# Norm statistics and the tail of the last FFN: reciprocal root spread by PE transposes, wider sums in the one-half norms, earlier square-root table load, reordered output transposes

A Trainium2 kernel in raw Bass, reviewed for correctness before it was run.

## The reference

~~~python
import math
import jax, jax.numpy as jnp
from jax import lax
import numpy as np
D_MODEL = 1024
BATCH = 1
SEQ = 256
DEPTH = 2
GRID_W = 64
CTX_LEN = 256
N_HEADS = 8
N_KV_HEADS = 2
HEAD_DIM = 64
GROUP = N_HEADS // N_KV_HEADS
ATTN_W = N_HEADS * HEAD_DIM
KV_W = N_KV_HEADS * HEAD_DIM
CONV_W = D_MODEL // 2
CONV_K = 3
WINDOW = 128
BLOCK = 128
D_FF = 2816
ROPE_THETA = 10000.0
EPS = 1e-6
N_MOD = 9
NEG_INF = -1e30
PROJ_SIZES = (ATTN_W, KV_W, KV_W, CONV_W, CONV_W, CONV_W, D_MODEL, D_MODEL)
PROJ_W = ATTN_W + 2 * KV_W + 3 * CONV_W + 2 * D_MODEL
kernel_name = 'hybrid_dit_gqa_sink_shortconv_macaron'
def _split_points(sizes):
    return [int(s) for s in np.cumsum(sizes)[:-1]]
def rmsnorm(x, w):
    xf = x.astype(jnp.float32)
    y = xf * lax.rsqrt(jnp.mean(xf * xf, axis=-1, keepdims=True) + EPS)
    return (y * w.astype(jnp.float32)).astype(x.dtype)
def modulate(h, shift, scale):
    return h * (1 + scale) + shift
def swiglu(h, wi, wo):
    a, g = jnp.split(h @ wi, 2, axis=-1)
    return (jax.nn.silu(g) * a) @ wo
def axial_rope_tables(n_rows):
    row = jnp.broadcast_to(jnp.arange(n_rows)[:, None], (n_rows, GRID_W)).reshape(-1)
    col = jnp.broadcast_to(jnp.arange(GRID_W)[None, :], (n_rows, GRID_W)).reshape(-1)
    n_freq = HEAD_DIM // 4
    inv = ROPE_THETA ** (-jnp.arange(n_freq, dtype=jnp.float32) / n_freq)
    ang_r = row.astype(jnp.float32)[:, None] * inv
    ang_c = col.astype(jnp.float32)[:, None] * inv
    return (jnp.cos(ang_r)[:, None, :], jnp.sin(ang_r)[:, None, :],
            jnp.cos(ang_c)[:, None, :], jnp.sin(ang_c)[:, None, :])
def _rot_half(y, cos, sin):
    y1, y2 = jnp.split(y, 2, axis=-1)
    return jnp.concatenate([y1 * cos - y2 * sin, y2 * cos + y1 * sin], axis=-1)
def apply_axial_rope(t, tables):
    cos_r, sin_r, cos_c, sin_c = tables
    tr, tc = jnp.split(t.astype(jnp.float32), 2, axis=-1)
    out = jnp.concatenate([_rot_half(tr, cos_r, sin_r), _rot_half(tc, cos_c, sin_c)], axis=-1)
    return out.astype(t.dtype)
def _sink_logits(sink, lead_shape, n_q):
    s = sink.astype(jnp.float32).reshape(N_KV_HEADS, GROUP)[:, :, None, None]
    return jnp.broadcast_to(s, tuple(lead_shape) + (N_KV_HEADS, GROUP, n_q, 1))
def windowed_attention_with_context(q, k, v, kc, vc, sink):
    B, S = q.shape[0], q.shape[1]
    nb = S // BLOCK
    L = kc.shape[1]
    scale = HEAD_DIM ** -0.5
    qb = q.reshape(B, nb, BLOCK, N_KV_HEADS, GROUP, HEAD_DIM)
    pad = ((0, 0), (BLOCK, BLOCK), (0, 0), (0, 0))
    kp = jnp.pad(k, pad).reshape(B, nb + 2, BLOCK, N_KV_HEADS, HEAD_DIM)
    vp = jnp.pad(v, pad).reshape(B, nb + 2, BLOCK, N_KV_HEADS, HEAD_DIM)
    kw = jnp.concatenate([kp[:, :-2], kp[:, 1:-1], kp[:, 2:]], axis=2)
    vw = jnp.concatenate([vp[:, :-2], vp[:, 1:-1], vp[:, 2:]], axis=2)
    s_loc = jnp.einsum('bnqkgd,bnjkd->bnkgqj', qb, kw, preferred_element_type=jnp.float32) * scale
    s_ctx = jnp.einsum('bnqkgd,bjkd->bnkgqj', qb, kc, preferred_element_type=jnp.float32) * scale
    blk = jnp.arange(nb)[:, None, None]
    qpos = blk * BLOCK + jnp.arange(BLOCK)[None, :, None]
    kpos = (blk - 1) * BLOCK + jnp.arange(3 * BLOCK)[None, None, :]
    valid = (jnp.abs(kpos - qpos) <= WINDOW) & (kpos >= 0) & (kpos < S)
    s_loc = jnp.where(valid[None, :, None, None], s_loc, NEG_INF)
    logits = jnp.concatenate([s_ctx, s_loc, _sink_logits(sink, (B, nb), BLOCK)], axis=-1)
    p = jax.nn.softmax(logits, axis=-1).astype(v.dtype)
    p_ctx, p_loc = p[..., :L], p[..., L:L + 3 * BLOCK]
    o = (jnp.einsum('bnkgqj,bjkd->bnqkgd', p_ctx, vc)
         + jnp.einsum('bnkgqj,bnjkd->bnqkgd', p_loc, vw))
    return o.reshape(B, S, ATTN_W)
def context_attention(qc, kc, vc, sink):
    B, L = qc.shape[0], qc.shape[1]
    qg = qc.reshape(B, L, N_KV_HEADS, GROUP, HEAD_DIM)
    s = jnp.einsum('bqkgd,bjkd->bkgqj', qg, kc, preferred_element_type=jnp.float32) * (HEAD_DIM ** -0.5)
    logits = jnp.concatenate([s, _sink_logits(sink, (B,), L)], axis=-1)
    p = jax.nn.softmax(logits, axis=-1)[..., :L].astype(vc.dtype)
    return jnp.einsum('bkgqj,bjkd->bqkgd', p, vc).reshape(B, L, ATTN_W)
def short_conv(u, w):
    up = jnp.pad(u, ((0, 0), (1, 1), (0, 0)))
    return up[:, :-2] * w[0] + up[:, 1:-1] * w[1] + up[:, 2:] * w[2]
def gated_merge(o_attn, y_conv, ga, gb, w_oa, w_ob, w_out):
    m = jax.nn.sigmoid(ga) * (o_attn @ w_oa) + jax.nn.sigmoid(gb) * (y_conv @ w_ob)
    return m @ w_out
def trunk_layer(x, xc, c_act, cc_act, tables, w_ada, b_ada, norm_w, ffn1_wi, ffn1_wo, w_in,
                conv_w, sink, w_oa, w_ob, w_out, ffn2_wi, ffn2_wo, last):
    B, S = x.shape[0], x.shape[1]
    L = xc.shape[1]
    mod = (c_act @ w_ada + b_ada).reshape(B, N_MOD, 1, D_MODEL)
    modc = (cc_act @ w_ada + b_ada).reshape(N_MOD, D_MODEL)
    x = x + 0.5 * mod[:, 2] * swiglu(modulate(rmsnorm(x, norm_w[0]), mod[:, 0], mod[:, 1]), ffn1_wi, ffn1_wo)
    xc = xc + 0.5 * modc[2] * swiglu(modulate(rmsnorm(xc, norm_w[0]), modc[0], modc[1]), ffn1_wi, ffn1_wo)
    splits = _split_points(PROJ_SIZES)
    h = modulate(rmsnorm(x, norm_w[1]), mod[:, 3], mod[:, 4])
    hc = modulate(rmsnorm(xc, norm_w[1]), modc[3], modc[4])
    zq, zk, zv, zb, zc, zu, zga, zgb = jnp.split(h @ w_in, splits, axis=-1)
    if last:
        ck, cv = jnp.split(hc @ w_in[:, ATTN_W:ATTN_W + 2 * KV_W], 2, axis=-1)
    else:
        cq, ck, cv, cb, cc, cu, cga, cgb = jnp.split(hc @ w_in, splits, axis=-1)
    kc = ck.reshape(B, L, N_KV_HEADS, HEAD_DIM)
    vc = cv.reshape(B, L, N_KV_HEADS, HEAD_DIM)
    q = apply_axial_rope(zq.reshape(B, S, N_HEADS, HEAD_DIM), tables)
    k = apply_axial_rope(zk.reshape(B, S, N_KV_HEADS, HEAD_DIM), tables)
    v = zv.reshape(B, S, N_KV_HEADS, HEAD_DIM)
    o_attn = windowed_attention_with_context(q, k, v, kc, vc, sink)
    y_conv = zb * short_conv(zc * zu, conv_w)
    x = x + mod[:, 5] * gated_merge(o_attn, y_conv, zga, zgb, w_oa, w_ob, w_out)
    x = x + 0.5 * mod[:, 8] * swiglu(modulate(rmsnorm(x, norm_w[2]), mod[:, 6], mod[:, 7]), ffn2_wi, ffn2_wo)
    if not last:
        oc_attn = context_attention(cq.reshape(B, L, N_HEADS, HEAD_DIM), kc, vc, sink)
        yc_conv = cb * short_conv(cc * cu, conv_w)
        xc = xc + modc[5] * gated_merge(oc_attn, yc_conv, cga, cgb, w_oa, w_ob, w_out)
        xc = xc + 0.5 * modc[8] * swiglu(modulate(rmsnorm(xc, norm_w[2]), modc[6], modc[7]), ffn2_wi, ffn2_wo)
    return x, xc
def setup_inputs(seed: int = 0) -> dict:
    key = jax.random.key(seed)
    ks = jax.random.split(key, 20)
    def nrm(k, shape, scale):
        return jax.random.normal(k, shape, jnp.float32) * scale
    return {
        'x': nrm(ks[0], (BATCH, SEQ, D_MODEL), 1.0),
        'c': nrm(ks[1], (BATCH, D_MODEL), 1.0),
        'ctx': nrm(ks[2], (BATCH, CTX_LEN, D_MODEL), 1.0),
        'c_ctx': nrm(ks[3], (D_MODEL,), 1.0),
        'w_ada': nrm(ks[4], (DEPTH, D_MODEL, N_MOD * D_MODEL), 0.5 * D_MODEL ** -0.5),
        'b_ada': nrm(ks[5], (DEPTH, N_MOD * D_MODEL), 0.02),
        'norm_w': 1.0 + nrm(ks[6], (DEPTH, 3, D_MODEL), 0.02),
        'ffn1_wi': nrm(ks[7], (DEPTH, D_MODEL, 2 * D_FF), D_MODEL ** -0.5),
        'ffn1_wo': nrm(ks[8], (DEPTH, D_FF, D_MODEL), D_FF ** -0.5),
        'w_in': nrm(ks[9], (DEPTH, D_MODEL, PROJ_W), D_MODEL ** -0.5),
        'conv_w': nrm(ks[10], (DEPTH, CONV_K, CONV_W), CONV_K ** -0.5),
        'sink': nrm(ks[11], (DEPTH, N_HEADS), 0.5),
        'w_oa': nrm(ks[12], (DEPTH, ATTN_W, D_MODEL), ATTN_W ** -0.5),
        'w_ob': nrm(ks[13], (DEPTH, CONV_W, D_MODEL), CONV_W ** -0.5),
        'w_out': nrm(ks[14], (DEPTH, D_MODEL, D_MODEL), D_MODEL ** -0.5),
        'ffn2_wi': nrm(ks[15], (DEPTH, D_MODEL, 2 * D_FF), D_MODEL ** -0.5),
        'ffn2_wo': nrm(ks[16], (DEPTH, D_FF, D_MODEL), D_FF ** -0.5),
        'final_norm_w': 1.0 + nrm(ks[17], (D_MODEL,), 0.02),
    }
def reference(x, c, ctx, c_ctx, w_ada, b_ada, norm_w, ffn1_wi, ffn1_wo, w_in, conv_w, sink,
              w_oa, w_ob, w_out, ffn2_wi, ffn2_wo, final_norm_w):
    ROWS = x.shape[1] // GRID_W
    tables = axial_rope_tables(ROWS)
    c_act = jax.nn.silu(c)
    cc_act = jax.nn.silu(c_ctx)
    xc = ctx
    for i in range(DEPTH):
        x, xc = trunk_layer(x, xc, c_act, cc_act, tables, w_ada[i], b_ada[i], norm_w[i],
                            ffn1_wi[i], ffn1_wo[i], w_in[i], conv_w[i], sink[i],
                            w_oa[i], w_ob[i], w_out[i], ffn2_wi[i], ffn2_wo[i],
                            i == DEPTH - 1)
    return rmsnorm(x, final_norm_w)
_drawn_inputs = setup_inputs
def setup_inputs(seed=0):
    import zlib
    import numpy as np
    out = dict(_drawn_inputs(seed))
    spreads = {}
    factors = {'ctx': 3.357, 'norm_w': 4.582, 'sink': 8.0, 'final_norm_w': 2.88}
    for name, (base, spread) in spreads.items():
        noise = np.random.default_rng([zlib.crc32(name.encode()), seed]).standard_normal(out[name].shape)
        drawn = base * np.exp(spread * noise) if base else spread * noise
        out[name] = __import__('jax').numpy.asarray(drawn.astype(out[name].dtype))
    for name, factor in factors.items():
        out[name] = (out[name] * factor).astype(out[name].dtype)
    return out
~~~

## The kernel before

This version passed the check below.

Parts that the change does not touch are left out, as marked.

~~~python
from contextlib import ExitStack
import numpy as np
import concourse.bass as bass
from concourse import mybir
P = 128
F32 = mybir.dt.float32
F32R = mybir.dt.float32r
ALU = mybir.AluOpType
ACT = mybir.ActivationFunctionType
AX_X = mybir.AxisListType.X
D = 1024
DC = D // P
SEQ = 256
CTX = 256
TOK = SEQ + CTX
DEPTH = 2
NMOD = 9
HEADS, KV_HEADS, HD = 8, 2, 64
ATTN_W, KV_W, CONV_W = HEADS * HD, KV_HEADS * HD, D // 2
CC = CONV_W // P
CONV_K = 3
WINDOW = 128
GRID_W = 64
DFF = 2816
FC = DFF // P
GROUPS = FC // 2
EPS = 1e-6
SCALE = HD ** -0.5
NEG = -1e30
# ... lines 30 to 36 left out
RING = 4
PIECE = 8 * P
V_NORM, V_CONV, V_FIN, V_C = 0, 48, 72, 80
V_BADA = 96
NVEC = V_BADA + DEPTH * NMOD * DC
# ... lines 42 to 56 left out
N_CONST = 2 * SEQ + 5 * P
N_SOON = 2 * SEQ + P
SHORT_AT = 112
LEAD = 16
# ... lines 61 to 63 left out
WI_P, WO_P, OA_P, OB_P, OUT_P = 4 * GROUPS, FC, CC, CC, DC
UNITS = ["kv", "q0", "q1", "c0", "u0", "b0", "c1", "u1", "b1"] + [f"g{i}" for i in range(8)]
PROJ_P = 2 * len(UNITS)
ACT_UNITS = [u for u, k in enumerate(UNITS) if k[0] in "qkcg"]
DVE_UNITS = [u for u, k in enumerate(UNITS) if k[0] in "ub"]
# ... lines 69 to 81 left out
FIRST, LOADED, PIECES = piece_plan()
ADA_BATCHES = ((0, "wi", 2, 4), (0, "wo", 6, 2), (1, "wi", 8, 4), (1, "wo", 12, 2), (2, "wi", 14, 4))
def ada_batch(f, which):
    return next((b for b, (g, w, _, _) in enumerate(ADA_BATCHES) if (g, w) == (f, which)), None)
QUARTERS = 4
# ... lines 87 to 93 left out
PAIRS = 4
def bank_of(m):
    return (m + 4) % 8
def build(nc, x, c, ctx, c_ctx, w_ada, b_ada, norm_w, ffn1_wi, ffn1_wo, w_in, conv_w, sink, w_oa, w_ob, w_out,
          ffn2_wi, ffn2_wo, final_norm_w, consts, out):
    stack = ExitStack()
    with stack:
        def sb(name, shape, dt=F32):
            return stack.enter_context(nc.sbuf_tensor(name, shape, dt))
        def sem(name):
            return stack.enter_context(nc.semaphore(name))
        X = sb("X", [P, DC, TOK])
        with ExitStack() as r:
            r.enter_context(nc.sbuf_tensor("h_lead", [P, LEAD], F32))
            hH = r.enter_context(nc.sbuf_tensor("hH", [P, DC, TOK], F32R))
            hL = r.enter_context(nc.sbuf_tensor("hL", [P, DC, TOK], F32R))
        with ExitStack() as r:
            nearH = r.enter_context(nc.sbuf_tensor("nearH", [P, DC, TOK], F32R))
            nearL = r.enter_context(nc.sbuf_tensor("nearL", [P, DC, TOK], F32R))
# ... lines 113 to 118 left out
        T = sb("T", [P, 4, TOK])
        cst = sb("cst", [P, N_CONST])
        VT = sb("VT", [P, NVEC])
# ... lines 122 to 132 left out
        with ExitStack() as r:
            acc = r.enter_context(nc.sbuf_tensor("acc", [P, 2, D], F32))
            with ExitStack() as s:
                GH = s.enter_context(nc.sbuf_tensor("GH", [P, FC, TOK], F32R))
                GL = s.enter_context(nc.sbuf_tensor("GL", [P, FC, TOK], F32R))
            with ExitStack() as s:
                acc2 = s.enter_context(nc.sbuf_tensor("acc2", [P, 2, D], F32))
                late_sums = s.enter_context(nc.sbuf_tensor("late_sums", [P, 2, 2, D // 32], F32))
            with ExitStack() as s:
                s.enter_context(nc.sbuf_tensor("products_front", [P, FC - 6, TOK], F32))
                adaA = s.enter_context(nc.sbuf_tensor("adaA", [P, D], F32))
                rowS = s.enter_context(nc.sbuf_tensor("rowS", [P, TOK], F32))
                adaB = s.enter_context(nc.sbuf_tensor("adaB", [P, D], F32))
                s.enter_context(nc.sbuf_tensor("products_mid", [P, 1 + FC - 4, TOK], F32))
                adaC = s.enter_context(nc.sbuf_tensor("adaC", [P, 2, D], F32))
            with ExitStack() as s:
                s.enter_context(nc.sbuf_tensor("before_squares", [P, 36, TOK], F32))
                sqT = s.enter_context(nc.sbuf_tensor("sqT", [P, 4, TOK], F32))
            with ExitStack() as s:
                def mb(name, shape, dt=F32):
                    return s.enter_context(nc.sbuf_tensor(name, shape, dt))
                QH = mb("QH", [P, 4, TOK], F32R)
                QL = mb("QL", [P, 4, TOK], F32R)
                KH = mb("KH", [P, TOK], F32R)
                KL = mb("KL", [P, TOK], F32R)
                V32 = mb("V32", [P, TOK])
                VT32 = mb("VT32", [P, 4, P])
                YH = mb("YH", [P, CC, TOK], F32R)
                YL = mb("YL", [P, CC, TOK], F32R)
                GA = mb("GA", [P, DC, TOK])
                PT = mb("PT", [P, 4, TOK])
                with ExitStack() as s2:
                    GB = s2.enter_context(nc.sbuf_tensor("GB", [P, DC, TOK], F32))
# ... lines 166 to 169 left out
            with ExitStack() as s:
                xin = s.enter_context(nc.sbuf_tensor("xin", [P, 4, D], F32))
                vin = s.enter_context(nc.sbuf_tensor("vin", [P, 3, P], F32))
                ada0a = s.enter_context(nc.sbuf_tensor("ada0a", [P, 4, D], F32))
                s.enter_context(nc.sbuf_tensor("around_rows", [P, 9, P], F32))
                ada0b = s.enter_context(nc.sbuf_tensor("ada0b", [P, 8, D], F32))
            with ExitStack() as s:
                yout = s.enter_context(nc.sbuf_tensor("yout", [P, 2, D], F32))
                weighed = s.enter_context(nc.sbuf_tensor("weighed", [P, DC, SEQ], F32))
        ps = [stack.enter_context(nc.psum_tensor(f"ps{i}", [P, TOK], F32)) for i in range(4)]
        scored = stack.enter_context(nc.psum_tensor("scored", [P, 2, TOK], F32))
        turned = stack.enter_context(nc.psum_tensor("turned", [P, 2, TOK], F32))
# ... lines 182 to 205 left out
        ada_out = sem("ada_out")
        vec_T, vec_out, c_silu = sem("vec_T"), sem("vec_out"), sem("c_silu")
        x_T = sem("x_T")
        x_ready = sem("x_ready")
        sq_done = sem("sq_done")
        sq_four = sem("sq_four")
        sq_pair = sem("sq_pair")
        mean_mm = sem("mean_mm")
        rms = sem("rms")
        rms_diag = sem("rms_diag")
        rms_row = sem("rms_row")
        hp_done = sem("hp_done")
        h_hi, h_lo = sem("h_hi"), sem("h_lo")
        a_out, g_silu = sem("a_out"), sem("g_silu")
        g_prod, g_hi, g_lo = sem("g_prod"), sem("g_hi"), sem("g_lo")
        acc_mm = sem("acc_mm")
        oa_out, ob_out, ob_sum = sem("oa_out"), sem("ob_out"), sem("ob_sum")
        m_hi, m_lo = sem("m_hi"), sem("m_lo")
        proj_act, proj_dve = sem("proj_act"), sem("proj_dve")
# ... lines 225 to 236 left out
        T_AFTER = [TOK, TOK, TOK, TOK, TOK, SEQ, SEQ]
        T_NORM = [TOK, TOK, TOK, TOK, TOK, SEQ, SEQ]
        def halves(t):
            return t // SEQ
        def x_count(r, m, hf=0):
            if r == 0:
                return m + 1
            return DC + sum(DC * halves(T_AFTER[q]) for q in range(1, r)) + hf * DC + m + 1
        def norm_half(v, hf):
            return sum(halves(T_NORM[q]) for q in range(v)) + hf
        def h_order(v):
# ... lines 248 to 253 left out
        def h_of(v):
            return (nearH, nearL) if v == 4 else (hH, hL)
        def norm_bank(hf):
            return 7 if hf else 4
        def side(hf):
            return slice(hf * SEQ, (hf + 1) * SEQ)
        def h_span(v, hf):
# ... lines 261 to 289 left out
        def sum_tiles(v):
            return (0, 6) if beneath(v) else (0, 4, 6)
        def pair_count(v, hf, m):
            if halves(T_NORM[v]) == 1:
                return sum(2 * halves(T_NORM[q]) if halves(T_NORM[q]) == 2 else 1 for q in range(v)) + 1
            return 2 * norm_half(v, hf) + (1 if m == 4 else 2)
        def four_count(v, hf):
            each = [2 if q == 0 else 4 if beneath(q) else 3 for q in range(v + 1)]
            return sum(each[q] * halves(T_NORM[q]) for q in range(v)) + hf * each[v]
        BUSY = (2, 5, 5)
        FIN_DVE, FIN_ACT = (0, 1, 2, 3, 5, 6, 7), (4,)
        TURN = (0, 4, 5, 6, 7, 1, 2, 3)
        def chunk_at(v, i):
            return i if v == 0 else TURN[i]
        blank = hL[:, DC - 1, TOK - P:TOK].bitcast(F32)
        block = stack.enter_context(nc.Block())
        @block.sync
        def _(sp):
            sp.dma_start(cst[:, N_SOON:N_SOON + 2 * P], consts[:, N_SOON:N_SOON + 2 * P]).then_inc(in_c, 16)
# ... lines 309 to 400 left out
        def _(pool):
# ... lines 402 to 418 left out
            def add_squares(v):
                for hf in range(halves(T_NORM[v])):
                    q = norm_half(v, hf)
                    for i, (m, k) in enumerate(((0, 1), (2, 3), (0, 2)) + (((0, 4),) if beneath(v) else ())):
# ... lines 423 to 429 left out
                        nc.gpsimd.tensor_tensor(squares[m][:, side(hf)], squares[m][:, side(hf)],
                                                squares[k][:, side(hf)], ALU.add).then_inc(sq_four, 1)
            for b in range(4):
                pool.wait_ge(sq_done, 2 * b + 2)
# ... lines 434 to 445 left out
        def _(pe):
            mm = nc.tensor.matmul
            def triple(dst, wa, wb, ra, rb, start, stop, group_check=True):
                kw = {} if group_check else {"skip_group_check": True}
                mm(dst, wa, ra, start=start, stop=False, **kw)
# ... lines 451 to 480 left out
            def ada_late(b):
                pe.wait_ge(x_ready, x_count(b, DC - 1, 1))
                ada_spread_out(b)
            def opening(n0, v, ts, mids={}, between=None, ahead={}):
                nh = halves(T_NORM[v])
                banks = lambda j: 2 * (j % 2)
                def weights(j, k, b):
                    return slice(k * 2 * P + b * P, k * 2 * P + (b + 1) * P)
                def chunk(js, kk, cols, rows, mid=None, first=None):
# ... lines 490 to 501 left out
                    if mid is not None:
                        mid()
                    pe.wait_ge(h_lo, h_count(v, kk) if cols.stop - cols.start == TOK or kk >= 4 else h_count(v, kk, cols.start // SEQ))
                    for j in js:
                        s = (n0 + j) % RING
# ... lines 507 to 520 left out
                for hf in range(nh):
                    pe.wait_ge(x_ready, x_count(v, 4, nh - 1))
                    both = [j for j in (0, 1) if hf < halves(ts[j])]
                    pe.wait_ge(lo_done, n0 + both[-1] + 1)
# ... lines 525 to 530 left out
                for kk in (4, 6):
                    for j in (2, 3):
# ... lines 533 to 537 left out
                        if kk == 6:
                            last.then_inc(w_used, 1)
            def columns_piece(n0, j, banks, kh, t, i=0, cs=None, rows=(hH, hL)):
                cs = slice(0, t) if cs is None else cs
                s = (n0 + j) % RING
# ... lines 543 to 563 left out
            def last_rows(n0, k, ra, rb, t, v):
# ... lines 565 to 576 left out
                        if at < DC - 1 or hf < nh - 1:
                            last.then_inc(acc_mm, 1)
                        if hf == 1 and at == 2:
                            mean_squares(v, 0)
                        if hf == 1 and at == 5:
                            spread_roots(v, 0)
                last.then_inc(w_used, 2)
                if v == 5:
                    pe.wait_ge(x_ready, x_count(v, 1))
                    keep_busy(BUSY[0])
                    for m in (0, 6, 4, 7):
                        single_sum(v, m)
                    keep_busy(BUSY[1])
                    spread_roots(v, 0)
                    keep_busy(BUSY[2])
                if v == 6:
                    turn_out(1)
                    turn_out(2)
                    for m in (0, 4, 6, 7):
                        single_sum(v, m)
                    for i in (3, 4, 0, 5, 6, 7):
                        turn_out(i)
            def single_sum(v, m):
                q = norm_half(v, 0)
                if m == 0:
                    pe.wait_ge(x_ready, x_count(v, 0))
                    pe.wait_ge(sq_four, four_count(v, 0) + 3)
                elif m == 4:
                    pe.wait_ge(sq_pair, pair_count(v, 0, 4))
                else:
                    pe.wait_ge(sq_done, DC * q + m + 1)
                for tb in range(2):
                    last = mm(ps[4][:, 2 * tb:2 * tb + 2], squares[m][:, tb * P:(tb + 1) * P], meanM[:, 0:2],
                              start=(m == 0 and tb == 0), stop=(m == 7), skip_group_check=True)
                if m == 7:
                    last.then_inc(mean_mm, 1)
            def turn_out(i):
                m = chunk_at(6, i)
                pe.wait_ge(x_ready, x_count(6, 4))
                if i in FIN_ACT:
                    pe.wait_ge(fin_act, FIN_ACT.index(i) + 1)
                else:
# ... lines 619 to 626 left out
            def mean_squares(v, hf):
                q = norm_half(v, hf)
                wait(pe, x_ready, x_count(v, DC - 1 if hf else 0, halves(T_NORM[v]) - 1))
                for m in sum_tiles(v):
                    if m == 0:
# ... lines 632 to 645 left out
                    at = 4 * hf + 2 * tb
                    last = mm(ps[4][:, at:at + 2], first_squares[hf][:, b, tb * P:(tb + 1) * P], meanM[:, 0:2],
                              start=(hf == 0 and b == 0 and tb == 0), stop=(b == 3), skip_group_check=True)
                if (hf, b) == (1, 3):
                    last.then_inc(mean_mm, 2)
            def stir(n, bank=7):
                for _ in range(n):
                    mm(ps[bank][:, 0:P], blank, blank, start=True, stop=True, skip_group_check=True)
            def spread_roots(v, hf):
                pe.wait_ge(rms_diag, norm_half(v, hf) + 1 if v > 0 else 2)
                mm(ps[norm_bank(hf)][:, 0:SEQ], meanM, T[:, 2, side(hf)], start=True, stop=True, skip_group_check=True
                   ).then_inc(rms_row, 1)
            def second_norm(v):
                return {(0, 1, "within"): lambda: mean_squares(v, 1), (0, 2, "within"): lambda: spread_roots(v, 1)}
            def ffn(f, v):
                l, name = f // 2, "12"[f % 2]
                t = T_NORM[v]
                n0 = FIRST["wi" + name, l]
                def first_group():
                    if n0 > 0:
                        opening(n0, v, (t, t), second_norm(v) if halves(t) == 2 else {},
# ... lines 667 to 704 left out
            def rope(l, bi):
# ... lines 706 to 708 left out
                if o >= 2:
                    pe.wait_ge(rope_done, 5 * l + o - 1)
                mm(ps[4 + o % 2][:, 0:SEQ], rotM, T[:, min(bi, 3), 0:SEQ], start=True, stop=True).then_inc(rope_mm, 1)
            def unit_banks_free(l, u):
                if u >= 2:
# ... lines 714 to 852 left out
        def _(act):
            av = nc.scalar.activation
            def hi(n0, j=0, i=0):
# ... lines 856 to 859 left out
                    act.wait_ge(loaded[s], LOADED[n0 + j + 4 * i])
                    wait(act, w_used, n0 + j + 4 * i - RING + 1)
                else:
                    act.wait_ge(loaded[s], i * 16 + LOADED[n0 + j])
                    act.wait_ge(w_used, i * 4 + (n0 + j - RING + 1))
                av(wH[:, s, :], raw[:, s, :], ACT.Copy).then_inc(hi_done, 1)
            def square(v, i, hf):
                act.wait_ge(x_ready, x_count(v, i, hf))
                av(squares[i][:, side(hf)], X[:, chunk_at(v, i), side(hf)], ACT.Square).then_inc(sq_done, 1)
            def square_root(v, hf):
                act.wait_ge(mean_mm, norm_half(v, hf) + 1)
                av(root[:, hf, 0], ps[norm_bank(hf)][:, 0:4], ACT.Sqrt, bias=epsT[:, 0:1]).then_inc(rms, 1)
            def shift(v, m, hf):
                act.wait_ge(hp_done, h_count(v, m, hf))
                av(h_of(v)[0][:, m, h_span(v, hf)], T[:, m % 2, side(hf)], ACT.Identity,
                   bias=mod[:, 9 * (v // 3) + 3 * (v % 3), m, hf:hf + 1]).then_inc(h_hi, 1)
            def norm_act(v, n0):
                nh = halves(T_NORM[v])
                if v > 0:
                    if nh == 1:
                        av(stat[:, 0, 0:1], epsT[:], ACT.Sqrt)
                    for m in range(DC):
                        square(v, m, 0)
                        if v == 6 and m in FIN_ACT:
                            av(weighed[:, m, :], X[:, chunk_at(v, m), 0:SEQ], ACT.Copy,
                               scale=VT[:, V_FIN + chunk_at(v, m):V_FIN + chunk_at(v, m) + 1]).then_inc(fin_act, 1)
                if v == 5:
                    square_root(v, 0)
                elif v == 6:
                    square_root(v, 0)
# ... lines 890 to 896 left out
                elif v == 0:
# ... lines 898 to 904 left out
                    act.wait_ge(vec_out, 1)
                    av(cact[:].rearrange("p v k -> p (v k)"), VT[:, V_C:V_C + 16], ACT.Silu).then_inc(c_silu, 1)
                    av(stat[:, 0, 1:2], epsT[:], ACT.Sqrt)
                    act.wait_ge(mean_mm, 2)
                    av(root[:, :, 0], ps[4][:, 0:8].rearrange("p (h q) -> p h q", h=2), ACT.Sqrt, bias=epsT[:, 0:1]
                       ).then_inc(rms, 2)
                    hi(0)
                    for m, hf in h_order(v):
# ... lines 913 to 942 left out
            def silu_evac(f, t, i):
                static = isinstance(i, int)
                for b in range(2):
                    act.wait_ge(w_used, i * RING + (FIRST["wi" + "12"[f % 2], f // 2] + 4))
                    wait(act, g_lo, i * 2 + 2 * GROUPS * f)
                    av(T[:, 2 + b, 0:t], ps[2 + b][:, 0:t], ACT.Silu).then_inc(g_silu, 1)
                for b in range(2):
                    act.wait_ge(g_prod, i * 2 + (2 * GROUPS * f + b + 1))
                    if static:
                        dst = GH[:, 2 * i + b, span(t)]
                    else:
                        dst = GH[:, bass.ds(i * 2 + b, 1), span(t)].rearrange("p a t -> p (a t)")
                    av(dst, T[:, 2 + b, 0:t], ACT.Copy).then_inc(g_hi, 1)
            def ffn_act(f, v):
                l, name = f // 2, "12"[f % 2]
# ... lines 958 to 960 left out
                def value_evac(i):
                    for b in range(2):
                        act.wait_ge(w_used, i * RING + (n0w + 3))
                        av(T[:, b, 0:t], ps[b][:, 0:t], ACT.Copy).then_inc(a_out, 1)
                def group(i):
                    hi(n0, 2, i)
# ... lines 967 to 976 left out
                    group(i)
                i = GROUPS - 1
                hi(n0 + 4 * i + 2)
                hi(n0 + 4 * i + 3)
                silu_evac(f, t, i - 1)
                hi(n0 + 4 * i + 4)
                hi(n0 + 4 * i + 5)
                value_evac(i)
                silu_evac(f, t, i)
                n0 = FIRST["wo" + name, l]
                with act.Fori(0, FC // RING) as i:
                    for j in range(RING):
                        hi(n0, 2 + j, i)
                for j in range(FC // RING * RING, FC):
                    hi(n0 + 2 + j)
            def mixers_act(l):
                t = TOK if l == 0 else SEQ
                n0 = FIRST["proj", l]
                a0 = 26 * l
# ... lines 996 to 1010 left out
                def turned_probs(i):
                    act.wait_ge(pt_mm, step_count(l, i))
                    av(PT[:, i % tiles(l) % 2, :], turned[:, 0, :], ACT.Copy).then_inc(pt_act, 1)
                def head_out(i):
                    b, j = divmod(i, tiles(l))
                    act.wait_ge(pv_mm, weighed_after(l, i))
                    av(QH[:, b, out_span(l, j)], turned[:, 0, 0:SEQ], ACT.Copy).then_inc(o_hi, 1)
                def unit_evac(u):
                    kind = UNITS[u]
                    act.wait_ge(w_used, n0 + (3 if u == 0 else 2 * u + 2))
                    banks = [ps[2 * (u % 2) + b] for b in range(2)]
                    if kind == "kv":
                        av(T[:, 3, :], banks[0][:], ACT.Copy).then_inc(proj_act, 1)
                        av(V32[:], banks[1][:], ACT.Copy).then_inc(proj_act, 1)
                    elif kind[0] == "q":
                        for b in range(2):
                            bi = 2 * int(kind[1]) + b
                            if bi == 3:
                                act.wait_ge(q_lo, 5 * l + 1)
                            av(T[:, bi, 0:t], banks[b][:, 0:t], ACT.Copy).then_inc(proj_act, 1)
                    elif kind[0] == "c":
                        if kind == "c1":
                            act.wait_ge(y_lo, 4 * l + 2)
                        for b in range(2):
                            av(cC[:, b, 0:t], banks[b][:, 0:t], ACT.Copy).then_inc(proj_act, 1)
                    else:
                        i = int(kind[1])
                        if i == 4:
                            act.wait_ge(y_lo, 4 * l + 4)
                        G = GA if i < 4 else GB
# ... lines 1041 to 1043 left out
                def conv_high(pair):
                    for b in range(2):
                        act.wait_ge(proj_dve, 8 * l + 2 * DVE_UNITS.index(5 + 3 * pair) + b + 1)
                        av(YH[:, 2 * pair + b, span(t)], cY[:, b, 0:t], ACT.Copy).then_inc(y_hi, 1)
                hi(n0 + 4)
                hi(n0 + 5)
                unit_evac(0)
                for h in range(3, PROJ_P + 1):
# ... lines 1052 to 1064 left out
                    if h == 4:
                        act.wait_ge(rope_done, 5 * l + 1)
                        av(KH[:], T[:, 3, :], ACT.Copy).then_inc(q_hi, 1)
                    if h == 5:
                        act.wait_ge(v_T, l + 1)
                        av(VT32[:].rearrange("p b d -> p (b d)"), ps[6][:], ACT.Copy).then_inc(v_turned, 1)
                    if h in (5, 7):
                        for bi in (h - 5, h - 4):
                            act.wait_ge(rope_done, 5 * l + bi + 2)
                            av(QH[:, bi, 0:t], T[:, bi, 0:t], ACT.Copy).then_inc(q_hi, 1)
                    if h in (13, 19):
                        conv_high((h - 13) // 6)
                    if h % 2 == 0 and h >= 8 and h // 2 - 1 in ACT_UNITS:
                        unit_evac(h // 2 - 1)
                for n in range(FIRST["oa", l] + 3, FIRST["out", l] + 2):
                    hi(n)
                for m in range(DC):
                    act.wait_ge(ob_sum, 8 * l + m + 1)
                    av(hH[:, m, span(t)], GB[:, m, 0:t], ACT.Copy).then_inc(m_hi, 1)
                    if m in (0, 3):
                        hi(FIRST["out", l] + 2 + m // 3)
                for n in range(FIRST["out", l] + 4, FIRST["out", l] + DC + 2):
                    hi(n)
            act.dma_start(vin[0:48, 0, :], norm_w.rearrange("l j (k p) -> (l j k) p", p=P)).then_inc(in_vec, 16)
            act.dma_start(vin[V_CONV:72, 0, :], conv_w.rearrange("l j (k p) -> (l j k) p", p=P)).then_inc(in_vec, 16)
            act.dma_start(vin[V_FIN:80, 0, :], final_norm_w.rearrange("(k p) -> k p", p=P)).then_inc(in_vec, 16)
            act.dma_start(vin[V_C:88, 0, :], c.rearrange("b (k p) -> (b k) p", p=P)).then_inc(in_vec, 16)
            act.dma_start(vin[88:96, 0, :], c_ctx.rearrange("(k p) -> k p", p=P)).then_inc(in_vec, 16)
            for l in range(DEPTH):
                act.dma_start(vin[0:NMOD * DC, 1 + l, :],
                             b_ada[l].rearrange("(k p) -> k p", p=P)).then_inc(in_vec, 16)
# ... lines 1096 to 1104 left out
        def _(dve):
            tt, ts, stt = nc.vector.tensor_tensor, nc.vector.tensor_scalar, nc.vector.scalar_tensor_tensor
            steps = [0]
            def mark(ins):
                steps[0] += 1
                ins.then_inc(vec_step, 1)
            def settle():
                dve.wait_ge(vec_step, steps[0])
            def lo(n0, j=0, i=0):
# ... lines 1114 to 1118 left out
            def rows_evac(q):
                dve.wait_ge(ada_used, q + 1)
                wait(dve, ada_T, q)
                nc.vector.tensor_copy(rowS[:, 0:SEQ], ps[5][:, 0:SEQ]).then_inc(row_out, 1)
            def ada_evac(q):
                dve.wait_ge(ada_T, q + 1)
# ... lines 1125 to 1127 left out
                bias = bias.unsqueeze(3).broadcast_to([P, 2, 2, 2])
                tt(dst, part[:, :, :, 0, 0:2], bias, ALU.add).then_inc(ada_part, 1)
                dve.wait_ge(ada_part, q + 1)
                tt(dst, part[:, :, :, 1, 0:2], dst, ALU.add).then_inc(ada_out, 1)
            def batch_evac(b):
# ... lines 1133 to 1137 left out
                for v in range(2):
                    tt(mod[:, first:first + count, :, v], part[:, v], bias, ALU.add).then_inc(ada_out, 1)
            def ada_tile(dst, src, n, folded):
                k = n % DC
# ... lines 1142 to 1144 left out
                for v in range(2):
                    if k == 0:
                        ts(dst[:, v, :], src, cact[:, v, k:k + 1], None, ALU.mult).then_inc(acc_step, 1)
                    else:
                        dve.wait_ge(acc_step, 2 * n - 1 + v)
                        stt(dst[:, v, :], src, cact[:, v, k:k + 1], dst[:, v, :], ALU.mult, ALU.add).then_inc(acc_step, 1)
            def fold(src, dst, n):
                dve.wait_ge(acc_step, 2 * DC * (n + 1))
                nc.vector.tensor_reduce(dst, src[:].rearrange("p v (c i) -> p (v c) i", i=32), AX_X, ALU.add,
                                        apply_transpose=True).then_inc(ada_folded, 1)
            def inverse_root(v, hf):
                dve.wait_ge(rms, norm_half(v, hf) + 1)
                mark(nc.vector.reciprocal(root[:, hf, 1], root[:, hf, 0]))
                settle()
                for tb in range(2):
                    cs = slice(hf * SEQ + tb * P, hf * SEQ + (tb + 1) * P)
                    ins = ts(T[:, 2, cs], ident, root[:, hf, 1, 2 * tb:2 * tb + 1], float(D), ALU.mult, ALU.mult)
                ins.then_inc(rms_diag, 1)
            def add_pair(v, m, hf):
                q = norm_half(v, hf)
                dve.wait_ge(sq_done, DC * q + m + 2)
                tt(squares[m][:, side(hf)], squares[m][:, side(hf)], squares[m + 1][:, side(hf)], ALU.add
                   ).then_inc(sq_pair, 1)
            def scaled(v, m, hf):
                if m == 0:
                    dve.wait_ge(rms_row, norm_half(v, hf) + 1)
                if m >= 2:
                    dve.wait_ge(h_lo, h_count(v, m - 2, hf))
                stt(T[:, m % 2, side(hf)], X[:, m, side(hf)], normA[:, m, hf:hf + 1],
                    ps[norm_bank(hf)][:, 0:SEQ], ALU.mult, ALU.mult).then_inc(hp_done, 1)
            def low(v, m, hf):
                dve.wait_ge(h_hi, h_count(v, m, hf))
                stt(h_of(v)[1][:, m, h_span(v, hf)], T[:, m % 2, side(hf)], mod[:, 9 * (v // 3) + 3 * (v % 3), m, hf:hf + 1],
                    h_of(v)[0][:, m, h_span(v, hf)].bitcast(F32), ALU.add, ALU.subtract).then_inc(h_lo, 1)
            def gate(r, i, hf):
# ... lines 1180 to 1182 left out
                stt(X[:, m, side(hf)], ps[bank_of(m)][:, side(hf)], gateH[:, m, hf:hf + 1], X[:, m, side(hf)],
                    ALU.mult, ALU.add).then_inc(x_ready, 1)
            def gate_vector(r):
                l, q = (r - 1) // 3, (r - 1) % 3
# ... lines 1187 to 1190 left out
            def norm_dve(v, n0):
                nh = halves(T_NORM[v])
                if v > 0:
                    gate_vector(v)
                    if v < 6:
                        scale_vector(v)
                    for m in range(DC - 1):
                        gate(v, m, 0)
                        if v == 6 and m in FIN_DVE[:4]:
                            weigh(m)
                    if nh == 2:
                        add_pair(v, 4, 0)
                    gate(v, 7, 0)
                else:
                    for b in range(4):
                        dve.wait_ge(sq_done, 2 * b + 10)
                        tt(sqT[:, b, 0:SEQ], sqT[:, b, 0:SEQ], sqT[:, b, SEQ:TOK], ALU.add).then_inc(sq_pair, 1)
                if v == 6:
                    add_pair(v, 4, 0)
                    weigh(5)
                    weigh(6)
                    weigh(7)
                    dve.wait_ge(rms, norm_half(v, 0) + 1)
                    nc.vector.reciprocal(root[:, 0, 1], root[:, 0, 0]).then_inc(fin_root, 1)
                    dve.wait_ge(fin_root, 1)
                    for half in (1, 0):
                        dve.wait_ge(fin_T, DC if half == 0 else 4)
                        ts(yout[:, 1, half * TOK:(half + 1) * TOK], ps[2 + half][:], root[:, 0, 1, 2:3], None, ALU.mult
                           ).then_inc(fin_low, 1)
                elif v == 5:
                    add_pair(v, 4, 0)
                    lo(n0 + 1)
                    inverse_root(v, 0)
                elif v == 0:
                    dve.wait_ge(rms, 2)
                    mark(nc.vector.reciprocal(root[:, :, 1], root[:, :, 0]))
                    settle()
                    for tb in range(4):
                        ins = ts(T[:, 2, tb * P:(tb + 1) * P], ident, root[:, tb // 2, 1, 2 * (tb % 2):2 * (tb % 2) + 1],
                                 float(D), ALU.mult, ALU.mult)
                    ins.then_inc(rms_diag, 2)
                    dve.wait_ge(vec_out, 1)
                    for q in range(QUARTERS):
                        if q % 2 == 0:
                            lo(q)
                        rows_evac(q)
                        if q == 2:
                            lo(3)
                        ada_evac(q)
                        scale_vector(0, q + 1, slice(2 * q, 2 * q + 2))
# ... lines 1241 to 1286 left out
                if v in (1, 3):
                    batch_evac(v)
            def scale_vector(v, need=None, ks=slice(0, DC)):
                mi = 9 * (v // 3) + 3 * (v % 3)
                dve.wait_ge(ada_out, ada_ready(mi + 1) if need is None else need)
# ... lines 1292 to 1297 left out
            def weigh(i):
                m = chunk_at(6, i)
                dve.wait_ge(x_ready, x_count(6, i))
                ts(weighed[:, i, :], X[:, m, 0:SEQ], VT[:, V_FIN + m:V_FIN + m + 1], None, ALU.mult).then_inc(fin_dve, 1)
            def product(f, t, i):
                for b in range(2):
                    dve.wait_ge(g_silu, i * 2 + (2 * GROUPS * f + b + 1))
                    dve.wait_ge(a_out, i * 2 + (2 * GROUPS * f + b + 1))
                    tt(T[:, 2 + b, 0:t], T[:, 2 + b, 0:t], T[:, b, 0:t], ALU.mult).then_inc(g_prod, 1)
                for b in range(2):
                    dve.wait_ge(g_hi, i * 2 + (2 * GROUPS * f + b + 1))
# ... lines 1309 to 1404 left out
            def mixers_dve(l):
# ... lines 1406 to 1414 left out
                def unit_evac(u):
# ... lines 1416 to 1418 left out
                    if kind[0] == "u":
                        dve.wait_ge(proj_act, 26 * l + 2 * ACT_UNITS.index(u - 1) + 2)
                        for b in range(2):
                            tt(cU[:, b, 0:segs, 1:SEQ + 1], banks[b][:, 0:t].rearrange("p (s t) -> p s t", s=segs),
                               cC[:, b, 0:t].rearrange("p (s t) -> p s t", s=segs), ALU.mult).then_inc(proj_dve, 1)
                    else:
                        for b in range(2):
                            w = cY[:, b, 0:t]
                            tt(w, banks[b][:, 0:t], w, ALU.mult).then_inc(proj_dve, 1)
                def per_head(columns, b):
                    return columns[:].rearrange("p (l r b) -> p l b r", l=DEPTH, r=2)[:, l, b]
                def maxima(i):
# ... lines 1431 to 1440 left out
                    else:
# ... lines 1442 to 1444 left out
                        stt(stat[:, 1, 0:4].rearrange("p (r q) -> p r q", r=2),
                            stat[:, 0, 0:4].rearrange("p (r q) -> p r q", r=2), -SCALE,
                            per_head(sinkN, b).unsqueeze(2).broadcast_to([P, 2, 2]), ALU.mult, ALU.min).then_inc(s_max, 1)
                def normalise(i):
                    nq = 2 if i % tiles(l) == 2 else 1
# ... lines 1450 to 1454 left out
                    for r in range(2):
                        for q in range(nq):
                            cs = slice(0, TOK) if nq == 1 else slice(q * CTX, (q + 1) * CTX)
                            c = r * nq + q
                            ins = ts(T[:, 2 * (i % 2) + r, cs], T[:, 2 * (i % 2) + r, cs], stat[:, 5, c:c + 1], None, ALU.mult)
                    ins.then_inc(p_norm, 1)
                def turned_probs(i):
                    dve.wait_ge(pt_mm, step_count(l, i))
                    nc.vector.tensor_copy(PT[:, 2 + i % tiles(l) % 2, :], turned[:, 1, :]).then_inc(pt_dve, 1)
                def head_out(i):
                    b, j = divmod(i, tiles(l))
# ... lines 1466 to 1533 left out
            mark(nc.vector.memset(epsT[:], EPS))
            nc.vector.memset(blank, 0.0).then_inc(blank_set, 1)
            nc.vector.memset(ps[5][:], 0.0).then_inc(bank5_zero, 1)
            for hf in range(2):
                for b in range(4):
# ... lines 1539 to 1541 left out
            dve.wait_ge(vec_T, 1)
            nc.vector.tensor_copy(VT[:], ps[6][:, 0:NVEC]).then_inc(vec_out, 1)
            norm_dve(0, FIRST["wi1", 0])
            for l in range(DEPTH):
# ... lines 1546 to 1554 left out
_INS = ["x", "c", "ctx", "c_ctx", "w_ada", "b_ada", "norm_w", "ffn1_wi", "ffn1_wo", "w_in", "conv_w", "sink", "w_oa",
        "w_ob", "w_out", "ffn2_wi", "ffn2_wo", "final_norm_w"]
def kernel(**inputs):
# ... lines 1558 to 1561 left out
    for name in _INS + ["shape_consts"]:
        a = shape_constants() if name == "shape_consts" else np.ascontiguousarray(inputs[name])
        arrays[f"in_{name}"] = a
        args.append(nc.dram_tensor(f"in_{name}", a.shape, mybir.dt.from_np(a.dtype), kind="ExternalInput").ap())
    args.append(nc.dram_tensor("out", (1, SEQ, D), F32, kind="ExternalOutput").ap())
# ... lines 1567 to 1570 left out
~~~

## The change

The change shortens the serial chain of each RMS norm. The reciprocal root is now spread over partitions by transposing a broadcast column, instead of building a scaled diagonal on VectorE and multiplying it by `meanM`. In the two one-half norms (v = 5 and 6) the mean matmuls become 128 columns wide, and for v = 5 they are regrouped with the filler matmuls, so that TensorE stays busy. The square-root table is loaded ahead of the critical path. More of the final output transposes are issued before the last sums.

~~~diff
--- before.py
+++ after.py
@@ -211,9 +211,9 @@
         sq_four = sem("sq_four")
         sq_pair = sem("sq_pair")
         mean_mm = sem("mean_mm")
         rms = sem("rms")
-        rms_diag = sem("rms_diag")
+        rms_inv = sem("rms_inv")
         rms_row = sem("rms_row")
         hp_done = sem("hp_done")
         h_hi, h_lo = sem("h_hi"), sem("h_lo")
         a_out, g_silu = sem("a_out"), sem("g_silu")
@@ -295,9 +295,9 @@
             return 2 * norm_half(v, hf) + (1 if m == 4 else 2)
         def four_count(v, hf):
             each = [2 if q == 0 else 4 if beneath(q) else 3 for q in range(v + 1)]
             return sum(each[q] * halves(T_NORM[q]) for q in range(v)) + hf * each[v]
-        BUSY = (2, 5, 5)
+        BUSY = (1, 4, 6)
         FIN_DVE, FIN_ACT = (0, 1, 2, 3, 5, 6, 7), (4,)
         TURN = (0, 4, 5, 6, 7, 1, 2, 3)
         def chunk_at(v, i):
             return i if v == 0 else TURN[i]
@@ -582,20 +582,21 @@
                             spread_roots(v, 0)
                 last.then_inc(w_used, 2)
                 if v == 5:
                     pe.wait_ge(x_ready, x_count(v, 1))
+                    single_sum(v, 0)
                     keep_busy(BUSY[0])
-                    for m in (0, 6, 4, 7):
+                    for m in (4, 6, 7):
                         single_sum(v, m)
                     keep_busy(BUSY[1])
                     spread_roots(v, 0)
                     keep_busy(BUSY[2])
                 if v == 6:
-                    turn_out(1)
-                    turn_out(2)
+                    for i in (1, 2, 3, 0):
+                        turn_out(i)
                     for m in (0, 4, 6, 7):
                         single_sum(v, m)
-                    for i in (3, 4, 0, 5, 6, 7):
+                    for i in (4, 5, 6, 7):
                         turn_out(i)
             def single_sum(v, m):
                 q = norm_half(v, 0)
                 if m == 0:
@@ -605,9 +606,9 @@
                     pe.wait_ge(sq_pair, pair_count(v, 0, 4))
                 else:
                     pe.wait_ge(sq_done, DC * q + m + 1)
                 for tb in range(2):
-                    last = mm(ps[4][:, 2 * tb:2 * tb + 2], squares[m][:, tb * P:(tb + 1) * P], meanM[:, 0:2],
+                    last = mm(ps[4][:, tb * P:(tb + 1) * P], squares[m][:, tb * P:(tb + 1) * P], meanM,
                               start=(m == 0 and tb == 0), stop=(m == 7), skip_group_check=True)
                 if m == 7:
                     last.then_inc(mean_mm, 1)
             def turn_out(i):
@@ -651,11 +652,13 @@
             def stir(n, bank=7):
                 for _ in range(n):
                     mm(ps[bank][:, 0:P], blank, blank, start=True, stop=True, skip_group_check=True)
             def spread_roots(v, hf):
-                pe.wait_ge(rms_diag, norm_half(v, hf) + 1 if v > 0 else 2)
-                mm(ps[norm_bank(hf)][:, 0:SEQ], meanM, T[:, 2, side(hf)], start=True, stop=True, skip_group_check=True
-                   ).then_inc(rms_row, 1)
+                pe.wait_ge(rms_inv, norm_half(v, hf) + 1 if v > 0 else 2)
+                for tb in range(2):
+                    last = nc.tensor.transpose(ps[norm_bank(hf)][:, tb * P:(tb + 1) * P],
+                                               root[:, hf, 1, 2 * tb:2 * tb + 1].broadcast_to([P, P]), ident)
+                last.then_inc(rms_row, 1)
             def second_norm(v):
                 return {(0, 1, "within"): lambda: mean_squares(v, 1), (0, 2, "within"): lambda: spread_roots(v, 1)}
             def ffn(f, v):
                 l, name = f // 2, "12"[f % 2]
@@ -865,20 +868,25 @@
                 av(wH[:, s, :], raw[:, s, :], ACT.Copy).then_inc(hi_done, 1)
             def square(v, i, hf):
                 act.wait_ge(x_ready, x_count(v, i, hf))
                 av(squares[i][:, side(hf)], X[:, chunk_at(v, i), side(hf)], ACT.Square).then_inc(sq_done, 1)
+            def root_table():
+                av(root[:, 1, 0, 0:1], epsT[:], ACT.Sqrt)
             def square_root(v, hf):
                 act.wait_ge(mean_mm, norm_half(v, hf) + 1)
+                if halves(T_NORM[v]) == 1:
+                    av(root[:, 0, 0].rearrange("p (t n) -> p t n", t=2),
+                       ps[4][:, 0:SEQ].rearrange("p (t n) -> p t n", t=2)[:, :, 0:2], ACT.Sqrt, bias=epsT[:, 0:1]
+                       ).then_inc(rms, 1)
+                    return
                 av(root[:, hf, 0], ps[norm_bank(hf)][:, 0:4], ACT.Sqrt, bias=epsT[:, 0:1]).then_inc(rms, 1)
             def shift(v, m, hf):
                 act.wait_ge(hp_done, h_count(v, m, hf))
                 av(h_of(v)[0][:, m, h_span(v, hf)], T[:, m % 2, side(hf)], ACT.Identity,
                    bias=mod[:, 9 * (v // 3) + 3 * (v % 3), m, hf:hf + 1]).then_inc(h_hi, 1)
             def norm_act(v, n0):
                 nh = halves(T_NORM[v])
                 if v > 0:
-                    if nh == 1:
-                        av(stat[:, 0, 0:1], epsT[:], ACT.Sqrt)
                     for m in range(DC):
                         square(v, m, 0)
                         if v == 6 and m in FIN_ACT:
                             av(weighed[:, m, :], X[:, chunk_at(v, m), 0:SEQ], ACT.Copy,
@@ -982,8 +990,10 @@
                 hi(n0 + 4 * i + 4)
                 hi(n0 + 4 * i + 5)
                 value_evac(i)
                 silu_evac(f, t, i)
+                if f == 3:
+                    root_table()
                 n0 = FIRST["wo" + name, l]
                 with act.Fori(0, FC // RING) as i:
                     for j in range(RING):
                         hi(n0, 2 + j, i)
@@ -1082,8 +1092,10 @@
                     act.wait_ge(ob_sum, 8 * l + m + 1)
                     av(hH[:, m, span(t)], GB[:, m, 0:t], ACT.Copy).then_inc(m_hi, 1)
                     if m in (0, 3):
                         hi(FIRST["out", l] + 2 + m // 3)
+                if l == 1:
+                    root_table()
                 for n in range(FIRST["out", l] + 4, FIRST["out", l] + DC + 2):
                     hi(n)
             act.dma_start(vin[0:48, 0, :], norm_w.rearrange("l j (k p) -> (l j k) p", p=P)).then_inc(in_vec, 16)
             act.dma_start(vin[V_CONV:72, 0, :], conv_w.rearrange("l j (k p) -> (l j k) p", p=P)).then_inc(in_vec, 16)
@@ -1153,14 +1165,9 @@
                 nc.vector.tensor_reduce(dst, src[:].rearrange("p v (c i) -> p (v c) i", i=32), AX_X, ALU.add,
                                         apply_transpose=True).then_inc(ada_folded, 1)
             def inverse_root(v, hf):
                 dve.wait_ge(rms, norm_half(v, hf) + 1)
-                mark(nc.vector.reciprocal(root[:, hf, 1], root[:, hf, 0]))
-                settle()
-                for tb in range(2):
-                    cs = slice(hf * SEQ + tb * P, hf * SEQ + (tb + 1) * P)
-                    ins = ts(T[:, 2, cs], ident, root[:, hf, 1, 2 * tb:2 * tb + 1], float(D), ALU.mult, ALU.mult)
-                ins.then_inc(rms_diag, 1)
+                nc.vector.reciprocal(root[:, hf, 1], root[:, hf, 0]).then_inc(rms_inv, 1)
             def add_pair(v, m, hf):
                 q = norm_half(v, hf)
                 dve.wait_ge(sq_done, DC * q + m + 2)
                 tt(squares[m][:, side(hf)], squares[m][:, side(hf)], squares[m + 1][:, side(hf)], ALU.add
@@ -1197,9 +1204,9 @@
                     for m in range(DC - 1):
                         gate(v, m, 0)
                         if v == 6 and m in FIN_DVE[:4]:
                             weigh(m)
-                    if nh == 2:
+                    if nh == 2 or v == 5:
                         add_pair(v, 4, 0)
                     gate(v, 7, 0)
                 else:
                     for b in range(4):
@@ -1217,19 +1224,13 @@
                         dve.wait_ge(fin_T, DC if half == 0 else 4)
                         ts(yout[:, 1, half * TOK:(half + 1) * TOK], ps[2 + half][:], root[:, 0, 1, 2:3], None, ALU.mult
                            ).then_inc(fin_low, 1)
                 elif v == 5:
-                    add_pair(v, 4, 0)
                     lo(n0 + 1)
                     inverse_root(v, 0)
                 elif v == 0:
                     dve.wait_ge(rms, 2)
-                    mark(nc.vector.reciprocal(root[:, :, 1], root[:, :, 0]))
-                    settle()
-                    for tb in range(4):
-                        ins = ts(T[:, 2, tb * P:(tb + 1) * P], ident, root[:, tb // 2, 1, 2 * (tb % 2):2 * (tb % 2) + 1],
-                                 float(D), ALU.mult, ALU.mult)
-                    ins.then_inc(rms_diag, 2)
+                    nc.vector.reciprocal(root[:, :, 1], root[:, :, 0]).then_inc(rms_inv, 2)
                     dve.wait_ge(vec_out, 1)
                     for q in range(QUARTERS):
                         if q % 2 == 0:
                             lo(q)
~~~

## The check

The check is the build for the chip, then a run in the instruction-level simulator with its race detector on. The run must end, and the outputs must be finite and agree with the reference within bounds. The ways it can end:

A. it passes
B. a data race: two accesses to the same memory (SBUF, PSUM or DRAM) that nothing orders, a PSUM bank conflict among them
C. a semaphore race: a wait that different increments can meet, or an increment or clear that is not ordered with a wait and can change what the wait sees
D. deadlock or hang: instructions wait on each other for ever, whether the build finds the cycle, the simulator stops, or the run times out
E. NaN or inf turns up in an output or on the way
F. wrong values: finite, but they differ from the reference by more than the check allows
G. a read of memory that was never written or still holds another tile's data, or an access out of bounds
H. the build refuses the kernel: no space, an operand or instruction that the hardware rules do not allow, or a check of the builder such as low-precision accumulation
I. the chip stops the program with an error

## The review, before the run

**Root spreading.** `root[:, hf, 1, 2*tb:2*tb+1].broadcast_to([P, P])` holds inv[p] in every column. Its transpose puts inv[token] in column `token` of every partition, which is the row that `scaled` multiplies by. The old factors `float(D)` and `meanM` cancelled, so values agree. Both operands and PSUM are fp32. The two transposes share a bank, but nothing accumulates there, so cleared bits do no harm (the Trainium skill's PSUM page).

**Counts of `rms_inv`.** v = 0 increments by 2 and PE waits for 2. Afterwards each half adds 1 against `norm_half(v, hf) + 1`. ScalarE's read of bank 4 precedes the overwrite through `rms`, then the reciprocal, then `rms_inv`. Reuse of `root[:, hf, 1]` is ordered through `rms_row`. Safe.

**Wider sums.** Only `m == 0 and tb == 0` starts. That clears the bits of the whole bank, so the first tb = 1 matmul overwrites columns 128:256. ScalarE takes columns 0, 1, 128 and 129 into `root[:, 0, 0]` in (t n) order, which matches `2 * tb`. PE has waited `x_count(v, 1)` or `x_count(6, 4)`, so the gate has already read bank 4. Safe.

**`keep_busy` between sums 0 and 4.** Its body is not shown. The old code already ran it while ScalarE could be reading bank 4, so it must use another bank. The wait before it is unchanged.

**`add_pair` for v = 5.** It moved ahead of gate 7 and needs only squares 4 and 5, whose gates come earlier. It is still one `sq_pair` increment for this norm. No cycle.

**`root_table`.** It writes `root[:, 1, 0, 0:1]`. The last reader is the v = 4 reciprocal, ordered before it through `rms_inv`, `rms_row` and `hp_done`. Safe.

**Final transposes, v = 6.** This place deserves the least trust. `TURN = (0, 4, 5, 6, 7, 1, 2, 3)` maps positions 1, 2, 3, 4 to feature chunks 4, 5, 6, 7. Those chunks are the upper half of the output, `ps[2 + half]` with half = 1 for the second token block.

VectorE drains half 1 first, under `dve.wait_ge(fin_T, DC if half == 0 else 4)`. Four increments used to mean positions 1, 2, 3, 4, the whole upper half. The drain reads the full bank `ps[2 + half][:]`.

The new order is `for i in (1, 2, 3, 0)`, then the sums, then `for i in (4, 5, 6, 7)`. `turn_out`'s tail is hidden, but a threshold of `DC` for everything implies one `fin_T` increment per position. So `fin_T` reaches 4 after chunks 4, 5, 6 and 0. Chunk 7 (position 4) is the fifth increment.

The other waits do not cover it. The drain also follows `rms`, which follows `mean_mm` from `single_sum(v, 7)`. PE issues `turn_out(4)` after that sum, so the chain orders nothing about it. The PE write of chunk 7, `ps[3]` columns 384:512, and the VectorE read of all of `ps[3]` are unordered.

They are also two engines in one bank and the same quadrants, which the skill's PSUM page treats as a collision. ScalarE's drain of the first token block is hidden; if it uses the same threshold, `ps[1]` has the same fault.

PE will often win, because the square root and the reciprocal take time and `weighed[:, 4]` is ready early. The numbers may therefore come out right. If PE loses, the bytes read are finite leftovers of chunk 7's accumulation, since `bank_of(7)` is 3, so NaN is unlikely. A race detector should report the pair in either case.

The repair is to keep positions 1, 2, 3, 4 as the first four transposes, or to raise the half-1 threshold to 5.

**Remaining doubts.** The stride-0 transpose operand could upset the builder; it breaks no stated rule.

Chances: A 0.07, B 0.84, C 0.02, D 0.01, E 0.01, F 0.02, G 0.01, H 0.02, I 0.00.

Forecast: B.

## The result

The version failed with a data race.

~~~text
PsumBankConflict: PSUM bank conflict (core 0): Activation READ(ps1) and the earlier PE WRITE(ps1) both use PSUM bank 1, partitions 0-31, and nothing orders them: the earlier instruction is PE instruction #9748 and engine Activation is only synchronized with PE instructions through #9747. Two engines may not access one 2048-byte PSUM bank within the same 32-partition quadrant at the same time, reads included and whether or not their bytes overlap (here partitions 0-127 on PE and 0-127 on Activation): the bank is one single-ported RAM per partition and the hardware does not arbitrate. On trn2 the NEFF runs to completion and NRT reports TRAINIUM_NC_ERROR_TYPE_PSUM_COLLISION (NRT_EXEC_COMPLETED_WITH_ERR, code 1004), a colliding read can return corrupted data and a colliding Activation or DVE write is mostly dropped; measured for every pairing of a PE write, an Activation read or write and a DVE read or write in one block, clean across quadrants and across banks. Order the two with a semaphore wait, or put them on different banks. (neuron-cc's scheduler fences such pairs, in a pass concourse does not run; Tile serializes the accesses to each PSUM bank.)
Prior Instruction I-10031 :  PE Matmult wait:S[fin_act]>=1 out=[dt.float32@ps1_set+384:[[512, 128], [1, 128]]] in=[dt.float32@cst_set+640:[[1152, 128], [1, 128]], dt.float32@weighed_set+1024:[[2048, 128], [1, 128]]] start_tensor_calc=True stop_tensor_calc=True is_transpose=True tile_size=(128, 128) tile_position=(0, 0) 
Current Instruction I-11862 : ACT Activation wait:S[fin_T]>=4 out=[dt.float32@yout_set+512:[[2048, 128], [1, 512]]] in=[dt.float32@ps1_set:[[512, 128], [1, 512]], 0, dt.float32@root_set+4:[[16, 128], [1, 1]], 0] func=ActivationFunctionType.Copy  update:S[fin_out]++1
~~~

## The repair

A later version passed the same check. Against the failing version:

~~~diff
--- before.py
+++ after.py
@@ -585,23 +585,23 @@
                     pe.wait_ge(x_ready, x_count(v, 1))
                     single_sum(v, 0)
                     keep_busy(BUSY[0])
                     for m in (4, 6, 7):
                         single_sum(v, m)
                     keep_busy(BUSY[1])
                     spread_roots(v, 0)
                     keep_busy(BUSY[2])
                 if v == 6:
-                    for i in (1, 2, 3, 0):
+                    for i in (1, 2, 3, 4):
                         turn_out(i)
                     for m in (0, 4, 6, 7):
                         single_sum(v, m)
-                    for i in (4, 5, 6, 7):
+                    for i in (0, 5, 6, 7):
                         turn_out(i)
             def single_sum(v, m):
                 q = norm_half(v, 0)
                 if m == 0:
                     pe.wait_ge(x_ready, x_count(v, 0))
                     pe.wait_ge(sq_four, four_count(v, 0) + 3)
                 elif m == 4:
                     pe.wait_ge(sq_pair, pair_count(v, 0, 4))
                 else:
~~~

## Which parts matter

Each of these was run through the same check:

- only the part of the repair at lines 594 to 594 (from `for i in (1, 2, 3, 0):`) of the failing version: failed with a data race, as before
- only the part of the repair at lines 598 to 598 (from `for i in (4, 5, 6, 7):`) of the failing version: gave wrong values ("output 0 (1, 256, 1024): relative error 3.512e-01 (under 2e-2 is asked for); farthest at (0, 87, 1012): 0.15152506530284882 for 22.4669132232666")

## Why

**The fault.** Only the order of the final transposes is at fault: `for i in (1, 2, 3, 0):` before the last sums and `for i in (4, 5, 6, 7):` after them. The drains of the upper output half were left at a threshold of four. VectorE's wait is printed as `dve.wait_ge(fin_T, DC if half == 0 else 4)`. The tool message shows ScalarE's as `wait:S[fin_T]>=4`.

A count stands for whichever positions came first. With `TURN = (0, 4, 5, 6, 7, 1, 2, 3)`, positions 1, 2, 3 and 4 are feature chunks 4, 5, 6 and 7, which form the whole upper half. The earlier version issued 1, 2, the sums, then 3, 4, 0, 5, 6, 7, so the fourth increment of `fin_T` meant that the half was complete. In the failing version the first four are positions 1, 2, 3 and 0, which are chunks 4, 5, 6 and 0. Chunk 7 is the fifth.

**How the message arises.** The prior instruction reads `weighed_set+1024`. A position of `weighed` holds `SEQ` = 256 elements per partition, so 1024 is position 4. It writes `ps1_set+384`, the last 128 columns of bank 1, where chunk 7 of the first token block belongs. The current instruction is ScalarE reading all 512 columns of ps1 into `yout_set+512`.

PE runs `single_sum(v, 7)` before `turn_out(4)`. ScalarE's wait on `mean_mm`, followed by `fin_T>=4`, therefore orders it only behind PE work that precedes the transposes of position 4. This agrees with "only synchronized with PE instructions through #9747", one before #9748. The page does not print which instruction #9747 is.

**The repair.** It swaps positions 0 and 4 in the two loops. The first four increments again mean chunks 4 to 7. The later positions 0, 5, 6 and 7 are chunks 0 to 3, the half that VectorE drains only after `DC` increments by its printed wait; ScalarE's wait for that half is in lines left out. The read is now ordered behind every write of its bank by `fin_T` itself, so this cures the fault and does not merely silence the checker.

Both lines are needed, as the runs of parts show.

- With line 594 alone, the order is 1, 2, 3, 4, the sums, then 4, 5, 6, 7. Position 4 is written again after the threshold is met, and the run raced as before.
- With line 598 alone, position 4 is never turned and position 0 is turned twice. No race was reported, because nothing writes the upper half late. The values were wrong instead. The farthest one, at (0, 87, 1012), lies in chunk 7 (features 896 to 1023) and token block 0, one of the two blocks left unwritten.

The rest of the change is unaltered in the repaired version, which passed. The transposed reciprocal roots, wider sums, `BUSY`, `root_table` and the moved `add_pair` therefore have no part in this failure.

**Not settled.** VectorE's drain of ps[3] has the same threshold and should race in the same way by the code, but the run named only the ps1 pair. Raising both upper-half thresholds to five should also order the accesses (not run). The time cost of doing position 4, with its wait on `fin_act`, before the sums is not shown.

## On a chip

Yes, if the PE write and the ScalarE read overlap: the Trainium skill's page "PSUM — Partial Sum Buffer" says such a pair in one bank and quadrant raises `PSUM_COLLISION`, ends with status 1004 and can return wrong data to the reader. If the read came wholly before the write, chunk 7's columns would be stale and the output wrong; that follows from the code. Nothing shown says how often either would happen on a chip.

## The review in hindsight

The review was right in cause and letter. The deciding step was to translate the count back into positions: "So `fin_T` reaches 4 after chunks 4, 5, 6 and 0. Chunk 7 (position 4) is the fifth increment." It then closed the obvious way out by noting that the chain through `mean_mm` ends before `turn_out(4)`.

It placed the conflict first on VectorE and ps[3], because that wait is printed, and named ScalarE with ps[1] conditionally. The tool reported the second pair, whose wait is in lines left out.

One side remark was not checked. It called the stale bytes "finite leftovers of chunk 7's accumulation". The gate for v = 6 reads only `side(0)`, columns 0:256, and `T_AFTER[6]` is `SEQ`, while chunk 7 is turned into columns 384:512. So the last update did not leave those bytes. By `gate` and `T_AFTER`, earlier full-width updates did put chunk 7 in those columns of bank 3, but whether their bytes last until the drain is not shown. The prediction of finite values fits the run of line 598 alone, where the unwritten block came out finite and wrong.

Of its two suggested repairs, the first, keeping positions 1 to 4 as the first four, is the one that passed.

## What to carry to other kernels

When producers are reordered, list again what each counting wait stands for: where one engine increments in order, as PE does here, a threshold of four means the first four issued, not a chosen four. Check every consumer of that semaphore on every engine, and check that each write into the bank it reads comes no later than the increment it waits for, or else itself waits for that read. A wait on another result of the same engine orders at most the work issued up to that result. When two loops share one set of indices, change them together, since a half-made change can duplicate one index and drop another.
